# A change to a kernel

A Trainium2 kernel in raw Bass. Each change is traced through the code before it is run; then its result is given, and at the end why.

## The inputs

From the reference program:

~~~python
D_MODEL = 1024
BATCH = 1
SEQ = 512
DEPTH = 2
CHUNK = 64
N_MIXERS = 2
EPS = 1e-6
A_HEADS = 16
A_KV_HEADS = 4
A_GROUP = A_HEADS // A_KV_HEADS
A_HEAD_DIM = 64
A_WINDOW = 128
A_WIN_CHUNKS = A_WINDOW // CHUNK
A_BAND = A_WIN_CHUNKS * CHUNK
A_QKV_DIM = (A_HEADS + 2 * A_KV_HEADS) * A_HEAD_DIM
REL_BUCKETS = 32
REL_MAX_DIST = 128
B_HEADS = 4
B_KEY_DIM = D_MODEL // 2
B_VAL_DIM = D_MODEL
B_HK = B_KEY_DIM // B_HEADS
B_HV = B_VAL_DIM // B_HEADS
B_GATE_RANK = 16
B_GATE_NORM = 16.0
B_IN_DIM = 2 * B_KEY_DIM + 2 * B_VAL_DIM + B_GATE_RANK
D_FF = 2816
CONV_W = 3
N_A_LAYERS = (DEPTH + 1) // 2
N_B_LAYERS = DEPTH // 2
NEG = -1e30
kernel_name = "hybrid_swa_sink_gla_convffn"
_drawn_inputs = setup_inputs
def setup_inputs(seed: int = 0) -> dict:
    key = jax.random.key(seed)
    ks = jax.random.split(key, 20)
    f32 = jnp.float32
    nrm = lambda k, shape, scale: jax.random.normal(k, shape, f32) * scale
    return {
        "x": nrm(ks[0], (BATCH, SEQ, D_MODEL), 1.0),
        "mix_norm": 1.0 + nrm(ks[1], (DEPTH, D_MODEL), 0.05),
        "ffn_norm": 1.0 + nrm(ks[2], (DEPTH, D_MODEL), 0.05),
        "final_norm": 1.0 + nrm(ks[3], (D_MODEL,), 0.05),
        "rel_bias": nrm(ks[4], (REL_BUCKETS, A_HEADS), 0.5),
        "a_w_qkv": nrm(ks[5], (N_A_LAYERS, D_MODEL, A_QKV_DIM), D_MODEL ** -0.5),
        "a_sinks": nrm(ks[6], (N_A_LAYERS, A_HEADS), 0.5),
        "a_w_o": nrm(ks[7], (N_A_LAYERS, A_HEADS * A_HEAD_DIM, D_MODEL), (A_HEADS * A_HEAD_DIM) ** -0.5),
        "b_w_in": nrm(ks[8], (N_B_LAYERS, D_MODEL, B_IN_DIM), D_MODEL ** -0.5),
        "b_w_gate": nrm(ks[9], (N_B_LAYERS, B_GATE_RANK, B_KEY_DIM), B_GATE_RANK ** -0.5),
        "b_gate_bias": nrm(ks[10], (N_B_LAYERS, B_KEY_DIM), 0.1),
        "b_norm": 1.0 + nrm(ks[11], (N_B_LAYERS, B_HV), 0.05),
        "b_w_o": nrm(ks[12], (N_B_LAYERS, B_VAL_DIM, D_MODEL), B_VAL_DIM ** -0.5),
        "f_w_up": nrm(ks[13], (DEPTH, D_MODEL, 2 * D_FF), D_MODEL ** -0.5),
        "f_conv_w": nrm(ks[14], (DEPTH, CONV_W, D_FF), CONV_W ** -0.5),
        "f_conv_b": nrm(ks[15], (DEPTH, D_FF), 0.02),
        "f_w_down": nrm(ks[16], (DEPTH, D_FF, D_MODEL), D_FF ** -0.5),
    }
def setup_inputs(seed=0):
    import zlib
    import numpy as np
    out = dict(_drawn_inputs(seed))
    spreads = {}
    factors = {'a_sinks': 8.0, 'f_conv_b': 3.413}
    for name, (base, spread) in spreads.items():
        noise = np.random.default_rng([zlib.crc32(name.encode()), seed]).standard_normal(out[name].shape)
        drawn = base * np.exp(spread * noise) if base else spread * noise
        out[name] = __import__('jax').numpy.asarray(drawn.astype(out[name].dtype))
    for name, factor in factors.items():
        out[name] = (out[name] * factor).astype(out[name].dtype)
    return out
~~~

## The kernel

This version passes the check below. Parts that the changes do not touch are left out, as marked.

~~~python
from contextlib import ExitStack
import numpy as np
import concourse.bass as bass
from concourse import mybir
F32, F32R, U32 = mybir.dt.float32, mybir.dt.float32r, mybir.dt.uint32
ALU, ACT, AX = mybir.AluOpType, mybir.ActivationFunctionType, mybir.AxisListType
P = 128
T = 512
D = 1024
KT_D = D // P
FF = 2816
FT = FF // P
# ... lines 13 to 33 left out
B_V, B_Q, B_K, B_G, B_O = 64, 72, 76, 80, 88
# ... lines 35 to 49 left out
B4, B5, B6, B7 = 4, 5, 6, 7
SETS = ((4, 5, 6), (7, 0, 1))
def trunk(nc, xT, gains, w_qkv, sinks, rel_bias, w_o, w_bin, w_ga, w_gate, b_norm, w_bo, w_up, conv_w, conv_b,
          w_down0, w_down1, onehot, ident, causal, causal_pair, out, bias_rows):
    with ExitStack() as ctx:
        place_at = [-(-nc.sbuf_base // 64) * 64]
        def place(name, shape, dt=F32, at=None):
            size = 4 * int(np.prod(shape[1:]))
            if at is None and dt == F32R:
                place_at[0] += (PHASE - place_at[0]) % ROW
            offset = place_at[0] if at is None else at
            if at is None:
# ... lines 62 to 66 left out
        XH = place("XH", [P, KT_D, T], F32R)
        XL = place("XL", [P, KT_D, T], F32R)
# ... lines 69 to 84 left out
        GA = place("GA", [P, KT_D, P], F32R)
# ... lines 86 to 166 left out
        S = place("S", [P, NCH // 2, HV])
        SG = place("SG", [P, KT_D, T])
        y_at = place_at[0] + (PHASE - place_at[0]) % ROW
        YH = place("YH", [P, KT_D, T], F32R)
        YL = place("YL", [P, KT_D, T], F32R)
# ... lines 172 to 185 left out
        fifth = {A_O + 4: (fifth_raw_a, fifth_hi_a, fifth_lo_a), B_O + 4: (fifth_raw_b, fifth_hi_b, fifth_lo_b)}
        PS = ctx.enter_context(nc.psum_tensor("PS", [P, 8, T], F32))
        raw_landed = [sem(f"raw_landed{s}") for s in range(SLOTS)]
        hi_ready, lo_ready = sem("hi_ready"), sem("lo_ready")
        unit_done = sem("unit_done")
        unit_evac = sem("unit_evac")
# ... lines 192 to 196 left out
        xh_ready, xl_ready = sem("xh_ready"), sem("xl_ready")
# ... lines 198 to 211 left out
        gal_ready, ga_done, ga_ready = sem("gal_ready"), sem("ga_done"), sem("ga_ready")
# ... lines 213 to 230 left out
        down_done, x_taken = sem("down_done"), sem("x_taken")
# ... lines 232 to 250 left out
        def _(sp):
            def load(u, src):
                if u >= SLOTS:
                    sp.wait_ge(unit_done, u - SLOTS + 1)
# ... lines 255 to 258 left out
            def load_all(u0, src, first, n):
                with sp.Fori(first, n - SLOTS + 1, SLOTS) as i:
                    for s in range(SLOTS):
                        sp.wait_ge(unit_done, i + (u0 + s - SLOTS + 1))
# ... lines 263 to 269 left out
            def load_up(layer, chunk):
# ... lines 271 to 279 left out
                for r in (1, 2):
                    sp.wait_ge(unit_done, u0 + last - SLOTS + r)
                    load_21(n + r, "Z1")
                    load_21(n + r, "Z3")
                sp.wait_ge(unit_done, u0 + last)
                load_down(n, "W22")
            def load_round(n, src, next_unit):
# ... lines 287 to 300 left out
                if src is not None and r == 2:
# ... lines 302 to 305 left out
            def load_chunk(n0, src=None, next_unit=0):
                for n in range(n0, n0 + 4):
                    load_round(n, src, next_unit)
                if src is not None:
# ... lines 310 to 330 left out
            load_chunk(4, w_bin, B_V)
            load_all(B_V, w_bin, SLOTS, 24)
            for u in range(B_O, B_O + 4):
                load(u, w_bo[u - B_O])
# ... lines 335 to 337 left out
            load_fifth(B_O + 4, w_bo[4])
            for u in range(B_O + 5, UP1):
                load(u, w_bo[u - B_O])
# ... lines 341 to 357 left out
        def _(pe):
            mm = nc.tensor.matmul
            def product(s, bank, hi, lo, kbs, wkb, start=True, stop=True, part_ready=None, wh=None, wl=None):
                wh, wl = wh or WH[s], wl or WL[s]
                last = None
                for n, kb in enumerate(kbs):
                    if part_ready is not None:
                        pe.wait_ge(part_ready[0], part_ready[1] + kb + 1)
                    c = (wkb + n) * P
                    for w, x in ((wh, hi), (wh, lo), (wl, hi)):
                        last = mm(PS[:, bank], w[:, c:c + P], x[:, kb],
                                  start=start and n == 0 and w is wh and x is hi,
                                  stop=stop and n == len(kbs) - 1 and w is wl)
                return last
            def unit(u, s, hi, lo, bank=None, banks=4, evacuated=None, **kw):
                pe.wait_ge(lo_ready, u + 1)
                if evacuated is not None:
                    pe.wait_ge(*evacuated)
                elif not isinstance(u, int) or u >= 4:
                    pe.wait_ge(unit_evac, u - banks + 1)
                product(s, s if bank is None else bank, hi, lo, range(KT_D), 0, **kw).then_inc(unit_done, 1)
            def mean_square(st):
                if st == 0:
                    pe.wait_ge(ss_ready, KT_D)
                    mm(PS[:, B4], ONES, SS[:], start=True, stop=True).then_inc(ms_done, 1)
                    return
                pe.wait_ge(ssl_ready, st)
                mm(PS[:, B4], ONESR[:], SSH[:], start=True, stop=False)
                mm(PS[:, B4], ONESR[:], SSL[:], start=False, stop=True).then_inc(ms_done, 1)
            def after_down(n, s):
                if s == 0:
                    pe.wait_ge(x_taken, COUNT[n, "W12"])
                if s == 1:
                    pe.wait_ge(x_taken, COUNT[n, "Z4"])
            def up_phase(layer, st, chunk):
                u0 = UP[layer] + 2 * F0[chunk]
                for j in range(SLOTS):
                    if chunk == 0:
                        unit(u0 + j, j, XH, XL, part_ready=(xl_ready, KT_D * st))
                    else:
                        after_down(8 * layer + 3, j)
                        if j == 3:
                            pe.wait_ge(value_ready, FT * layer + F0[1])
                        unit(u0 + j, j, XH, XL)
# ... lines 402 to 404 left out
                with pe.Fori(1, PAIRS[chunk], 1) as i:
                    unit(4 * i + u0, 0, XH, XL)
                    unit(4 * i + (u0 + 1), 1, XH, XL, evacuated=(value_ready, 2 * i + (gated - 1)))
                    unit(4 * i + (u0 + 2), 2, XH, XL)
                    unit(4 * i + (u0 + 3), 3, XH, XL, evacuated=(value_ready, 2 * i + gated))
            def down_product(n, name, bank, start, ready=None):
                pe.wait_ge(down_lo[name], n + 1)
                x = BLOCK[name]
                for kb in range(PAIRS[n // 4 % 2]):
                    if ready is not None:
                        pe.wait_ge(al_ready, ready(kb))
                    c = slice(kb * P, (kb + 1) * P)
                    for w, act_part in ((DH[name], AH), (DH[name], AL), (DL[name], AH)):
                        last = mm(PS[:, bank, 0:TH], w[:, c], act_part[:, kb, x],
                                  start=start and kb == 0 and w is DH[name] and act_part is AH,
                                  stop=kb == PAIRS[n // 4 % 2] - 1 and w is DL[name],
                                  skip_group_check=not start)
                last.then_inc(down_done, 1)
            def z1(n, ready=None):
                if n % 4 == 0:
                    pe.wait_ge(unit_done, chunk_end(n))
# ... lines 426 to 434 left out
            def w12(n, ready=None):
                if n % 4 == 1:
                    pe.wait_ge(unit_evac, chunk_end(n) - 2)
# ... lines 438 to 479 left out
            product(0, 0, XH, XL, range(0, FIRST // P), 0, stop=False, part_ready=(xl_ready, 0))
            pe.wait_ge(lo_ready, 1)
            product(0, 0, XH, XL, range(FIRST // P, 8), FIRST // P, start=False, part_ready=(xl_ready, 0))\
                .then_inc(unit_done, 1)
            pe.wait_ge(rel_landed, 32)
            mm(PS[0:A_HEADS, B5, 0:REL], RB[0:32, :], HOT[0:32, :], start=True, stop=True).then_inc(tb_done, 1)
            unit(1, 1, XH, XL)
            pe.wait_ge(lo_ready, 3)
            product(2, 2, XH, XL, range(0, 4), 0, stop=False)
            pe.wait_ge(onesr_ready, 1)
            mean_square(0)
            product(2, 2, XH, XL, range(4, 8), 4, start=False).then_inc(unit_done, 1)
            unit(3, 3, XH, XL)
            unit(4, 0, XH, XL)
            pe.wait_ge(consts, 16 * CONSTS)
            pe.wait_ge(unit_evac, A_V + 2)
# ... lines 496 to 502 left out
            unit(5, 1, XH, XL)
            def scores(k):
# ... lines 505 to 511 left out
                if p == 0:
                    pe.wait_ge(unit_evac, A_Q + 2 * g + 2)
                for j in range(2):
                    for half in range(2):
# ... lines 516 to 518 left out
                        last = mm(PS[:, B4 + k % 2, c:c + P], q, keys[:, first:first + P], start=True, stop=True)
                last.then_inc(scores_done, 1)
            def turn_probs(k):
                pe.wait_ge(p_ready, k + 1)
                if k >= 1:
                    pe.wait_ge(pt_ready, k)
                for i in range(4):
                    last = nc.tensor.transpose(PS[:, B6, i * P:(i + 1) * P], PB[:, k % 2, i], IDENT[:])
                last.then_inc(pt_done, 1)
            def values(k):
                g, p = divmod(k, 4)
                pe.wait_ge(pt_ready, k + 1)
                if k >= 1:
                    pe.wait_ge(ol_ready, k)
                for j in range(2):
                    for half in range(2):
                        last = mm(PS[64 * half:64 * half + 64, B7, j * P:(j + 1) * P],
                                  V[:, 1 - j if p else 0, p, g * HD:(g + 1) * HD], PT[:, k % 2, 2 * j + half],
                                  start=True, stop=True)
                last.then_inc(pv_done, 1)
            def out_part(u, kbs, hi, lo, start, stop):
                return product(u % 4, u % 4, hi, lo, kbs, kbs[0], start=start, stop=stop)
            for k in range(16):
                g, p = divmod(k, 4)
                if g < 3:
                    u = A_Q + 2 + k // 2
                    if k % 2 == 0:
                        pe.wait_ge(lo_ready, u + 1)
                        pe.wait_ge(unit_evac, u - 3)
                    last = out_part(u, range(4 * (k % 2), 4 * (k % 2) + 4), XH, XL, k % 2 == 0, k % 2 == 1)
                    if k % 2 == 1:
                        last.then_inc(unit_done, 1)
                else:
                    u = A_O + p
                    pe.wait_ge(lo_ready, u + 1)
                    pe.wait_ge(unit_evac, u - 3)
                    pe.wait_ge(ol_ready, 8)
                    out_part(u, range(0, 4), OH, OL, True, False)
                scores(k)
                if k >= 2:
                    turn_probs(k - 2)
                if k >= 3:
                    values(k - 3)
            pe.wait_ge(ol_ready, 12)
            out_part(A_O, range(4, 6), OH, OL, False, False)
            turn_probs(14)
            values(13)
            out_part(A_O + 1, range(4, 6), OH, OL, False, False)
            turn_probs(15)
            values(14)
            out_part(A_O + 2, range(4, 6), OH, OL, False, False)
            values(15)
            out_part(A_O + 3, range(4, 6), OH, OL, False, False)
            pe.wait_ge(ol_ready, 16)
            for u in range(A_O, A_O + 4):
                out_part(u, range(6, 8), OH, OL, False, True).then_inc(unit_done, 1)
            unit(A_O + 4, 0, OH, OL, wh=fifth[A_O + 4][1], wl=fifth[A_O + 4][2])
            for u in range(A_O + 5, A_O + 8):
                unit(u, u % 4, OH, OL)
            up_phase(0, 1, 0)
            down_phase(0, 0)
            w22(3)
# ... lines 581 to 593 stand in the diff
                    pe.wait_ge(wgr_ready, 2)
                if t >= 2:
                    pe.wait_ge(gk_ready, t - 1)
                mm(PS[:, B6 + t % 2], GAT[:, t * P:(t + 1) * P], WGR[:], start=True, stop=True).then_inc(z_done, 1)
            def cumulate(h):
                pe.wait_ge(gk_ready, 4)
                if h >= 2:
                    pe.wait_ge(e_ready, h - 1)
                for t in range(4):
                    last = mm(PS[:, B6 + h % 2, t * P:(t + 1) * P], GK[:, t, h * HK:(h + 1) * HK], CAUSAL[:],
                              start=True, stop=True)
                last.then_inc(cum_done, 1)
            def turn_values(j):
                pe.wait_ge(unit_evac, B_V + j + 1)
                if j == 0:
                    pe.wait_ge(std_ready, 3)
                if j == 1:
                    pe.wait_ge(ga_ready, 1)
                if j >= 2:
                    pe.wait_ge(vv_ready, j - 1)
                for t in range(4):
                    last = nc.tensor.transpose(PS[:, B4 + j % 2, t * P:(t + 1) * P],
                                               VTT[:, j % 2, t * P:(t + 1) * P], IDENT[:])
# ... lines 617 to 631 stand in the diff
                pe.wait_ge(kd_ready, h + 1)
                pe.wait_ge(ku_ready, h + 1)
                if h == 0:
                    pe.wait_ge(vv_ready, 8)
                if h >= 2:
                    pe.wait_ge(hstd_ready, h - 1)
                for p in range(4):
                    c = slice(p * P, (p + 1) * P)
                    mm(PS[:, B4, c], EN[:, h, c], EP[:, h, c], start=True, stop=True)
                    first, second = slice(p * P, p * P + CHUNK), slice(p * P + CHUNK, (p + 1) * P)
                    last = mm(PS[0:CHUNK, B4, second], EU[:, h, first], EP[:, h, second], start=True, stop=True)
                last.then_inc(a_done, 1)
            def head_keys(h):
                pe.wait_ge(carried, 2 * h + 1)
                for p in range(4):
                    c = slice(p * P, (p + 1) * P)
                    last = nc.tensor.transpose(PS[:, B5, c], EU[:, h, c], IDENT[:])
                last.then_inc(kut_done, 1)
            def state_updates(h):
                pe.wait_ge(kut_ready, h + 1)
                if h == 0:
                    pe.wait_ge(e_ready, 4)
                for p in range(3):
                    mm(PS[:, B6 + p // 2, (p % 2) * HV:(p % 2 + 1) * HV], KUT[:, p],
                       VV[:, p, h * HV:(h + 1) * HV], start=True, stop=True).then_inc(u_done, 1)
            def outputs(h):
                pe.wait_ge(am_ready, h + 1)
                pe.wait_ge(st_ready, 3 * (h + 1))
                pe.wait_ge(carried, 2 * h + 2)
                for vt in range(2):
                    v0 = h * HV + vt * P
                    if h >= 1:
                        pe.wait_ge(o_ready, 2 * (h - 1) + vt + 1)
                    for p in range(4):
                        c = slice(p * P, (p + 1) * P)
                        last = mm(PS[:, 2 + vt, c], VV[:, p, v0:v0 + P], AM[:, h % 2, p], start=True, stop=p == 0)
                        if p:
                            last = mm(PS[:, 2 + vt, c], S[:, p, vt * P:(vt + 1) * P], EP[:, h, c],
                                      start=False, stop=True)
                    last.then_inc(o_done, 1)
            def head_square(h):
                pe.wait_ge(hsum_ready, h + 1)
                if h < 3:
                    pe.wait_ge(am_ready, h + 2)
                mm(PS[:, B4], ONES, SQ[:, 0], start=True, stop=True).then_inc(hms_done, 1)
            for h in range(BH):
                head_scores(h)
                u = B_G + 2 * h
                if h == 0:
                    pe.wait_ge(unit_evac, B_G)
                unit(u, u % 4, XH, XL, bank=0, banks=2)
                head_keys(h)
                if h >= 1:
                    head_square(h - 1)
                pe.wait_ge(lo_ready, u + 2)
                pe.wait_ge(unit_evac, u)
                product((u + 1) % 4, 1, XH, XL, range(0, 4), 0, stop=False)
                state_updates(h)
                product((u + 1) % 4, 1, XH, XL, range(4, 8), 4, start=False).then_inc(unit_done, 1)
                outputs(h)
            for u in range(B_O, B_O + 4):
                pe.wait_ge(lo_ready, u + 1)
# ... lines 694 to 703 stand in the diff
            for u in range(B_O, B_O + 4):
                pe.wait_ge(yl_ready, 8)
                out_part(u, range(6, 8), YH, YL, False, True).then_inc(unit_done, 1)
            unit(B_O + 4, 0, YH, YL, wh=fifth[B_O + 4][1], wl=fifth[B_O + 4][2])
            for u in range(B_O + 5, B_O + 8):
                unit(u, u % 4, YH, YL)
            up_phase(1, 3, 0)
            down_phase(1, 0)
            w22(11)
            up_phase(1, 3, 1)
            down_phase(1, 1)
            def sums(half):
                pe.wait_ge(ss_ready, KT_D * 5 - 2)
                pe.wait_ge(sq_ready, KT_D * 5 - 1 + half)
                pe.wait_ge(last_sq_ready, half + 1)
                for j in range(2):
                    tokens = slice((2 * half + j) * P, (2 * half + j + 1) * P)
                    for i, squares in enumerate((SS, SQ[:, 0], SQ[:, 1])):
                        last = mm(PS[:, END_BANKS[half][0], j:j + 1], squares[:, tokens], ONES[:, 0:1],
                                  start=i == 0, stop=i == 2)
                last.then_inc(ms_done, 1)
            def spread(half):
                for j in range(2):
                    t = 2 * half + j
                    pe.wait_ge(diag_ready, t + 1)
                    last = mm(PS[:, END_BANKS[half][1], j * P:(j + 1) * P], ONES, STD[:, t * P:(t + 1) * P],
                              start=True, stop=True)
                last.then_inc(r_spread, 1)
            sums(0)
            w22(15)
            spread(0)
            sums(1)
            spread(1)
        @block.scalar
        def _(act):
            A = nc.scalar.activation
            def unit_hi(u, s, landed):
                act.wait_ge(raw_landed[s], landed)
                nc.scalar.copy(WH[s][:], WRAW[s][:]).then_inc(hi_ready, 1)
            def hi_unit(u):
                if u in fifth:
                    act.wait_ge(raw_landed[0], 16 * (u // 4) + 16)
                    nc.scalar.copy(fifth[u][1][:], fifth[u][0][:]).then_inc(hi_ready, 1)
                else:
                    unit_hi(u, u % 4, 16 * (u // 4) + 16)
            def after_wait(m):
                return slice(m, m + 1) if isinstance(m, int) else bass.ds(act.snap(m), 1)
            def x_hi(st, m):
                A(XH[:, m:m + 1, :], X[:, m:m + 1, :], ACT.Copy, scale=GAIN[:, st, m:m + 1]).then_inc(xh_ready, 1)
            def x_square(st, m):
                if KT_D * st + m >= 2:
                    act.wait_ge(ss_ready, m + (KT_D * st - 1))
                A(SQ[:, m % 2], X[:, m], ACT.Square).then_inc(sq_ready, 1)
            def x_tile(st, m, m_even=None):
                par = m % 2 if m_even is None else m_even
                if not isinstance(m, int) or KT_D * st + m >= 2:
                    act.wait_ge(ss_ready, m + (KT_D * st - 1))
                tile = after_wait(m)
                if st < 4:
                    A(XH[:, tile, :], X[:, tile, :], ACT.Copy, scale=GAIN[:, st, tile]).then_inc(xh_ready, 1)
                A(SQ[:, par:par + 1, :], X[:, tile, :], ACT.Square).then_inc(sq_ready, 1)
# ... lines 765 to 770 left out
            def gate_conv(layer, m, par):
                act.wait_ge(unit_evac, 2 * m + (UP[layer] + 2))
# ... lines 773 to 786 left out
            def weight_hi(n, name):
# ... lines 788 to 793 left out
                if name == "Z3" and n % 4 == 0:
                    act.wait_ge(unit_done, chunk_end(n))
# ... lines 796 to 840 left out
            def down_round(n, st, next_unit):
                r = n % 4
                whole = st is not None and r
# ... lines 844 to 858 left out
                elif next_unit is not None:
                    hi_unit(next_unit)
                    hi_unit(next_unit + 1)
            def ffn(layer, st):
                u0, n = UP[layer], 8 * layer
                for j in range(2):
                    act.wait_ge(unit_evac, u0 - 1 + j)
# ... lines 866 to 874 left out
                for r in range(4):
                    down_round(n + 4 + r, st + 1, None if layer else B_V)
                if layer == 0:
                    act.wait_ge(x_taken, COUNT[7, "W12"])
                    x_tile(st + 1, 6)
                    hi_unit(B_V + 2)
# ... lines 881 to 901 left out
            for m in range(2, KT_D):
# ... lines 903 to 907 left out
                if m == 5:
                    act.wait_ge(tb_done, 1)
                    nc.scalar.copy(TB[0:A_HEADS, :], PS[0:A_HEADS, B5, 0:REL]).then_inc(tb_ready, 1)
# ... lines 911 to 934 left out
            for g in range(KV):
                if g % 2 == 0:
                    act.wait_ge(unit_evac, g // 2 + 1)
# ... lines 938 to 941 left out
            for bank, tiles in ((B5, V[:, 0, 0:2]), (B6, V[:, 0, 2:4]), (B7, V[:, 1, 1:3]), (B4, V[:, 1, 3:4])):
# ... lines 943 to 952 left out
                A(ES[:, k % 2], SM[:, k % 2], ACT.Exp).then_inc(exp_done, 1)
            def probs_copy(k):
                act.wait_ge(pt_done, k + 1)
                if k >= 2:
                    act.wait_ge(pv_done, k - 1)
                nc.scalar.copy(PT[:, k % 2], PS[:, B6].rearrange("p (i c) -> p i c", i=4)).then_inc(pt_ready, 1)
            def o_view(k):
                return PS[:, B7, 0:2 * P].rearrange("p (j a q) -> p a j q", j=2, a=2)
            def o_tiles(t, k):
                g, p = divmod(k, 4)
                return t[:, 2 * g:2 * g + 2, p * P:(p + 1) * P].rearrange("p a (j q) -> p a j q", j=2)
            def o_hi(k):
                act.wait_ge(pv_done, k + 1)
                nc.scalar.copy(o_tiles(OH, k), o_view(k)).then_inc(oh_ready, 1)
            for k in range(16):
                g, p = divmod(k, 4)
                if k >= 2:
                    probs_copy(k - 2)
                if k >= 3:
                    o_hi(k - 3)
                softmax_exp(k)
                if k % 2 == 0 and k <= 8:
                    hi_unit(8 + k // 2)
                elif 9 <= k <= 12 and k != 10:
                    hi_unit(k + 3 if k > 9 else 13)
                elif k == 14:
                    hi_unit(A_O + 4)
            for k in range(14, 16):
                probs_copy(k)
                o_hi(k - 1)
            o_hi(15)
            for m in range(6):
                act.wait_ge(unit_evac, A_O + m + 1)
                x_tile(1, m)
                if m >= 1:
                    hi_unit(A_O + 4 + m)
            ffn(0, 1)
            std(2)
            def decays(h):
                act.wait_ge(cum_done, h + 1)
                nc.scalar.copy(EU[:, h], PS[:, B6 + h % 2]).then_inc(c_copied, 1)
                A(EP[:, h], PS[:, B6 + h % 2], ACT.Exp, scale=1.0 / GATE_NORM)
                A(EN[:, h], PS[:, B6 + h % 2], ACT.Exp, scale=-1.0 / GATE_NORM).then_inc(e_ready, 1)
                act.wait_ge(d_ready, h + 1)
                A(EU[:, h], EU[:, h], ACT.Exp, scale=1.0 / GATE_NORM)
                A(DEC[:, h], CL[:, h], ACT.Exp, scale=1.0 / GATE_NORM).then_inc(ln_ready, 1)
            def values_copy(j):
                act.wait_ge(vtt_done, j + 1)
                nc.scalar.copy(VV[:, :, j * P:(j + 1) * P], PS[:, B4 + j % 2].rearrange("p (t f) -> p t f", t=4))\
                   .then_inc(vv_ready, 1)
            def gates(t0):
                for t in (t0, t0 + 1):
                    act.wait_ge(z_done, t + 1)
                    A(GT[:, t, 0], PS[:, B6 + t % 2], ACT.Abs).then_inc(act_step, 1)
                for t in (t0, t0 + 1):
                    act.wait_ge(act_step, 3 * t0 + 2)
                    A(GT[:, t, 0], GT[:, t, 0], ACT.Exp, scale=-1.0).then_inc(act_step, 1)
                for t in (t0, t0 + 1):
                    act.wait_ge(act_step, 3 * t0 + 4)
                    A(GT[:, t, 1], GT[:, t, 0], ACT.Ln, bias=1.0).then_inc(act_step, 1)
            for j in range(16):
# ... lines 1014 to 1022 stand in the diff
                act.wait_ge(kut_done, h + 1)
                nc.scalar.copy(KUT[:], PS[:, B5].rearrange("p (i c) -> p i c", i=4)).then_inc(kut_ready, 1)
            def head_outputs(h):
                for vt, o in ((0, EN), (1, EU)):
                    act.wait_ge(o_done, 2 * h + vt + 1)
                    nc.scalar.copy(o[:, h], PS[:, 2 + vt]).then_inc(act_step, 1)
                    if h >= 1 and vt == 0:
                        act.wait_ge(hms_done, h)
                    A(SQ[:, vt], PS[:, 2 + vt], ACT.Square).then_inc(o_ready, 1)
            def head_std(h):
                act.wait_ge(hms_done, h + 1)
                if h >= 1:
                    act.wait_ge(y_ready, 2 * h)
                A(STD[:], PS[:, B4], ACT.Sqrt, bias=EPSC[:], scale=1.0 / HV).then_inc(hstd_ready, 1)
            def silu(j):
                act.wait_ge(unit_evac, B_G + j + 1)
                A(SG[:, j], SG[:, j], ACT.Silu).then_inc(sg_ready, 1)
            def head_hi(h):
                for vt in range(2):
                    act.wait_ge(y_ready, 2 * h + vt + 1)
                    nc.scalar.copy(YH[:, 2 * h + vt], (EN if vt == 0 else EU)[:, h]).then_inc(yh_ready, 1)
            for h in range(BH):
                u = B_G + 2 * h
                hi_unit(u + 3)
                if h >= 2:
                    head_hi(h - 2)
                silu(2 * h)
                head_keys(h)
                if h >= 1:
                    head_std(h - 1)
                hi_unit(u + 4)
                silu(2 * h + 1)
                head_outputs(h)
            head_hi(2)
            hi_unit(B_O + 3)
            head_std(3)
            head_hi(3)
            hi_unit(B_O + 4)
            for m in range(6):
                act.wait_ge(unit_evac, B_O + m + 1)
                x_tile(3, m)
                if m >= 1:
                    hi_unit(B_O + 4 + m)
            ffn(1, 3)
            A(WARM[:, 1:2], EPSC[:], ACT.Sqrt)
            for half in range(2):
                tokens = slice(half * TH, (half + 1) * TH)
                if half == 0:
                    act.wait_ge(ss_ready, KT_D * 5 - 3)
                act.wait_ge(x_taken, COUNT[15, ("Z4", "W12")[half]])
                A(SQ[:, 0, tokens], X[:, 6, tokens], ACT.Square).then_inc(sq_ready, 1)
                A(X[:, 6, tokens], X[:, 6, tokens], ACT.Copy, scale=GAIN[:, 4, 6:7]).then_inc(gained, 1)
                act.wait_ge(last_sq_ready, half + 1)
                A(X[:, 7, tokens], X[:, 7, tokens], ACT.Copy, scale=GAIN[:, 4, 7:8]).then_inc(gained, 1)
                act.wait_ge(ms_done, 5 + half)
                A(RMS[:, 2 * half:2 * half + 2], PS[:, END_BANKS[half][0], 0:2], ACT.Sqrt, bias=EPSC[:],
                  scale=1.0 / D).then_inc(std_ready, 1)
        @block.vector
        def _(dve):
            tt, stt, ts = nc.vector.tensor_tensor, nc.vector.scalar_tensor_tensor, nc.vector.tensor_scalar
            steps = [0]
# ... lines 1084 to 1087 left out
            def lo(u, s):
                dve.wait_ge(hi_ready, u + 1)
                tt(WL[s][:], WRAW[s][:], WH[s][:].bitcast(F32), ALU.subtract).then_inc(lo_ready, 1)
            def lo_unit(u):
                if u in fifth:
                    raw, high, low = fifth[u]
                    dve.wait_ge(hi_ready, u + 1)
                    tt(low[:], raw[:], high[:].bitcast(F32), ALU.subtract).then_inc(lo_ready, 1)
# ... lines 1096 to 1099 left out
            def x_lo(st, m):
                tile = tile_of(m)
                dve.wait_ge(xh_ready, m + (KT_D * st + 1))
                stt(XL[:, tile, :], X[:, tile, :], GAIN[:, st, tile], XH[:, tile, :].bitcast(F32),
                    ALU.mult, ALU.subtract).then_inc(xl_ready, 1)
            def x_add(u_last, m, bank, n=1):
                tile = tile_of(m)
                dve.wait_ge(unit_done, u_last + 1)
                tt(X[:, tile, :], PS[:, bank:bank + 1], X[:, tile, :], ALU.add).then_inc(unit_evac, n)
# ... lines 1109 to 1115 left out
            def evacuate_gate(layer, m, par):
                dve.wait_ge(unit_done, UP[layer] + 2 * m + 1)
                tt(GS[:, par, 2:T + 2], PS[:, 2 * par], R[:], ALU.mult).then_inc(unit_evac, 2)
# ... lines 1119 to 1127 left out
            def values(layer, m, par):
                dve.wait_ge(unit_done, UP[layer] + 2 * m + 2)
# ... lines 1130 to 1176 left out
            def sum_z4(n):
# ... lines 1178 to 1181 left out
                else:
                    dve.wait_ge(unit_done, chunk_end(n) - 1)
# ... lines 1184 to 1257 left out
            def down_rounds(n, st, next_unit):
# ... lines 1259 to 1301 left out
                if st is not None:
                    x_lo(st, 0)
                take_z1(m)
                if st is not None:
# ... lines 1306 to 1309 left out
                if st is not None:
                    x_lo(st, 3)
                take_z4(m)
                if next_unit is not None:
                    lo_unit(next_unit)
                if st is not None:
                    x_lo(st, 4)
                take_z3(m)
                if st is not None:
                    x_lo(st, 5)
                if next_unit is not None:
                    lo_unit(next_unit + 1)
            def ffn(layer, st):
# ... lines 1323 to 1337 left out
                down_rounds(n + 4, None if layer else st + 1, None if layer else B_V)
                if layer == 0:
# ... lines 1340 to 1343 left out
                    lo_unit(B_V + 2)
# ... lines 1345 to 1348 left out
            for m in range(KT_D):
# ... lines 1350 to 1352 left out
                if m == 1:
                    rest = slice(FIRST, D)
                    dve.wait_ge(hi_ready, 1)
                    tt(WL[0][:, rest], WRAW[0][:, rest], WH[0][:, rest].bitcast(F32), ALU.subtract).then_inc(lo_ready, 1)
# ... lines 1357 to 1364 left out
            for t in range(2):
                dve.wait_ge(unit_done, A_K + t + 1)
# ... lines 1367 to 1369 left out
                last.then_inc(unit_evac, 1)
                if t:
                    lo_unit(4)
            for t in range(2):
                dve.wait_ge(unit_done, A_V + t + 1)
                tt(VT[:, t], PS[:, 2 + t], R[:], ALU.mult).then_inc(unit_evac, 1)
                lo_unit(5 + t)
            def queries(u):
                dve.wait_ge(unit_done, u + 1)
                by_chunk = lambda t: t.rearrange("p (c q) -> p c q", q=CHUNK)
                a = CHUNK * (u % 2)
                tt(QT[:, (u - A_Q) // 2 % 2, :, a:a + CHUNK], by_chunk(PS[:, u % 4]), by_chunk(R[:]), ALU.mult)\
                    .then_inc(unit_evac, 1)
# ... lines 1383 to 1422 left out
                    o_lo(k - 3)
                if k % 2 == 0 and 2 <= k <= 10:
                    lo_unit(7 + k // 2)
                elif 11 <= k <= 13:
                    lo_unit(k + 2)
                if k >= 1:
                    softmax_divide(k - 1)
            softmax_divide(15)
            o_lo(13)
            lo_unit(A_O + 4)
            o_lo(14)
            o_lo(15)
            for m in range(6):
                x_add(A_O + m, m, m % 4)
                if m >= 2:
                    lo_unit(A_O + 3 + m)
                x_lo(1, m)
            ffn(0, 1)
            square_lo(2)
            inverse_rms(2)
            dve.wait_ge(ga_done, 1)
            dve.wait_ge(small_set, 3)
            link(tt(KS[:, 0], PS[:, B5], R[:], ALU.mult))
            for first in GA_ROWS:
                rows = slice(first, first + RANK)
                nc.vector.tensor_copy(GAT[rows, :], KS[rows, 0]).then_inc(gah_ready, 1)
            dve.wait_ge(gah_ready, 4)
            rows = slice(2 * LO, 2 * LO + RANK)
            tt(GAT[rows, :], KS[rows, 0], GAT[rows, :].bitcast(F32), ALU.subtract).then_inc(ga_ready, 1)
            def log_gates(t):
                dve.wait_ge(act_step, 3 * (t - t % 2) + t % 2 + 5)
                stt(GK[:, t], PS[:, B6 + t % 2], 0.0, GT[:, t, 1], ALU.min, ALU.subtract).then_inc(gk_ready, 1)
            def by_pair(decays):
                pairs = decays.rearrange("p (c j) -> p c j", j=2)
                return pairs[:, :, 0], pairs[:, :, 1]
            def to_last(h):
                dve.wait_ge(c_copied, h + 1)
                chunks = EU[:, h].rearrange("p (c t) -> p c t", t=CHUNK)
                link(nc.vector.tensor_copy(CL[:, h], chunks[:, :, CHUNK - 1]))
                tt(chunks, CL[:, h].unsqueeze(2).to_broadcast([P, NCH, CHUNK]), chunks, ALU.subtract).then_inc(d_ready, 1)
            for j in range(16):
                u = B_V + j
                dve.wait_ge(unit_done, u + 1)
                if j < 8:
                    if j >= 2:
                        dve.wait_ge(vtt_done, j - 1)
                    tt(VTT[:, j % 2], PS[:, j % 4], R[:], ALU.mult).then_inc(unit_evac, 1)
                elif j < 12:
                    h = j - 8
                    dve.wait_ge(epr_ready, h + 1)
                    stt(EP[:, h], PS[:, j % 4], B_SCALE, EP[:, h], ALU.mult, ALU.mult).then_inc(unit_evac, 1)
                else:
                    h = j - 12
                    if h >= 2:
                        dve.wait_ge(ku_ready, h - 1)
                    tt(KS[:, h % 2], PS[:, j % 4], R[:], ALU.mult).then_inc(unit_evac, 1)
                    dve.wait_ge(unit_evac, u + 1)
                    dve.wait_ge(ln_ready, h + 1)
                    tt(EN[:, h], KS[:, h % 2], EN[:, h], ALU.mult).then_inc(kd_ready, 1)
                    link(tt(DEC2[:, h], *by_pair(DEC[:, h]), ALU.mult))
                lo_unit(u + 3)
# ... lines 1484 to 1492 stand in the diff
                dve.wait_ge(a_done, h + 1)
                nc.vector.copy_predicated(AM[:, h % 2], CAUSAL2[:].bitcast(U32).unsqueeze(1).to_broadcast([P, 4, P]),
                                          PS[:, B4].rearrange("p (i c) -> p i c", i=4)).then_inc(am_ready, 1)
            def states(h):
                for p in range(3):
                    dve.wait_ge(u_done, 3 * h + max(p, 1) + 1)
                    u = PS[:, B6 + p // 2, (p % 2) * HV:(p % 2 + 1) * HV]
                    if p == 0:
                        nc.vector.tensor_copy(S[:, 1], u).then_inc(st_ready, 1)
                    else:
                        dve.wait_ge(st_ready, 3 * h + p)
                        stt(S[:, p + 1], S[:, p], DEC2[:, h, p:p + 1], u, ALU.mult, ALU.add).then_inc(st_ready, 1)
            def head_norm(h):
                dve.wait_ge(hstd_ready, h + 1)
                link(nc.vector.reciprocal(STD[:], STD[:]))
                for vt, o in ((0, EN), (1, EU)):
                    link(stt(o[:, h], o[:, h], BNORM[:, vt:vt + 1], STD[:], ALU.mult, ALU.mult))
                    dve.wait_ge(sg_ready, 2 * h + vt + 1)
                    tt(o[:, h], o[:, h], SG[:, 2 * h + vt], ALU.mult).then_inc(y_ready, 1)
            def head_lo(h):
                for vt, o in ((0, EN), (1, EU)):
                    dve.wait_ge(yh_ready, 2 * h + vt + 1)
                    tt(YL[:, 2 * h + vt], o[:, h], YH[:, 2 * h + vt].bitcast(F32), ALU.subtract).then_inc(yl_ready, 1)
            for h in range(BH):
                u = B_G + 2 * h
                mask(h)
                lo_unit(u + 3)
                if h >= 2:
                    head_lo(h - 2)
                dve.wait_ge(unit_done, u + 1)
                tt(SG[:, 2 * h], PS[:, 0], R[:], ALU.mult).then_inc(unit_evac, 1)
                states(h)
                dve.wait_ge(unit_done, u + 2)
                tt(SG[:, 2 * h + 1], PS[:, 1], R[:], ALU.mult).then_inc(unit_evac, 1)
                if h >= 1:
                    head_norm(h - 1)
                lo_unit(u + 4)
            head_lo(2)
            lo_unit(B_O + 3)
            head_norm(3)
            head_lo(3)
            lo_unit(B_O + 4)
            for m in range(6):
                x_add(B_O + m, m, m % 4)
                if m >= 2:
                    lo_unit(B_O + 3 + m)
                x_lo(3, m)
            ffn(1, 3)
            def last_square(half, behind):
                tokens = (t2, t1)[half]
                dve.wait_ge(x_taken, COUNT[15, behind])
                last = X[:, KT_D - 1, tokens]
                tt(SQ[:, 1, tokens], last, last, ALU.mult).then_inc(last_sq_ready, 1)
            def last_inverse(half):
                dve.wait_ge(std_ready, 5 + half)
                inverse = RMS[:, 2 * half:2 * half + 2]
                link(nc.vector.reciprocal(inverse, inverse))
                for t in (2 * half, 2 * half + 1):
                    ts(STD[:, t * P:(t + 1) * P], IDENT[:], RMS[:, t:t + 1], None, ALU.mult).then_inc(diag_ready, 1)
            def last_scale(half, tiles):
                tokens = (t2, t1)[half]
# ... lines 1554 to 1572 left out
        def _(pool):
# ... lines 1574 to 1578 left out
            def sum_square(st, m, par=None):
                par = m % 2 if par is None else par
# ... lines 1581 to 1630 left out
            link(nc.gpsimd.memset(GA[:].bitcast(F32), 0.0))
            pool.wait_ge(consts, 16 * CONSTS)
            link(nc.gpsimd.tensor_copy(GA[:, :, 0:RANK], GARAW[:]))
            link(nc.gpsimd.tensor_copy(GA[:, :, 2 * LO:2 * LO + RANK], GARAW[:]))
            link(nc.gpsimd.tensor_copy(GA[:, :, 3 * LO:3 * LO + RANK], GARAW[:]))
            nc.gpsimd.tensor_tensor(GA[:, :, LO:LO + RANK], GARAW[:], GA[:, :, 0:RANK].bitcast(F32), ALU.subtract)\
# ... lines 1637 to 1655 left out
            pool.wait_ge(ga_done, 1)
            nc.gpsimd.memset(AM[:], 0.0).then_inc(am_zero, 1)
            pool.wait_ge(am_zero, 1)
            for h in range(BH):
                pool.wait_ge(unit_evac, B_K + h + 1)
# ... lines 1661 to 1749 left out
~~~

## The check

Each version is built for the chip and then run in the instruction-level simulator with its race detector on. The run must end, and the outputs must be finite and agree with the reference within bounds. A version can fail by a data race, a semaphore race, a deadlock, NaN or inf, wrong values, a read of memory that it has not written, or a refusal by the build. The simulator fills memory that was never written with NaN and refuses most reads of bytes that still belong to an earlier tile. The race detector takes semaphore waits and drains, with what follows from them, as order. Queue order serves between TensorE's matmuls and transposes, except in the row-tile case below; on another engine it does not order a compute instruction's write after an earlier compute instruction's read, whatever the distance. It also counts as data races, when nothing orders them, two engines on one PSUM bank and 32-partition quadrant, reads included; two matmuls from different row tiles of one tiling mode into one bank and quadrant; and two Pool instructions in which different Q7 cores both read or both write the same 16 partitions, the cores being counted from each operand's start partition. A wait on an engine's compute instruction covers its earlier compute instructions. Most reads of SBUF or PSUM bytes last written under another tensor's name are refused, padding included.

## Change 1, to the kernel above

~~~diff
--- before.py
+++ after.py
@@ -581,13 +581,20 @@
             up_phase(0, 1, 1)
             down_phase(0, 1)
             w22(7)
+            def low_rank(kbs):
+                for kb in kbs:
+                    pe.wait_ge(xl_ready, 2 * KT_D + kb + 1)
+                    for x in (XH, XL):
+                        last = mm(PS[:, B5], GA[:, kb], x[:, kb], start=kb == 0 and x is XH,
+                                  stop=kb == KT_D - 1 and x is XL)
+                return last
             pe.wait_ge(gal_ready, 1)
-            for kb in range(KT_D):
-                pe.wait_ge(xl_ready, 2 * KT_D + kb + 1)
-                for x in (XH, XL):
-                    last = mm(PS[:, B5], GA[:, kb], x[:, kb], start=kb == 0 and x is XH,
-                              stop=kb == KT_D - 1 and x is XL)
-            last.then_inc(ga_done, 1)
+            low_rank(range(0, 6))
+            after_down(7, 0)
+            pe.wait_ge(lo_ready, B_V + 1)
+            pe.wait_ge(unit_evac, B_V - 3)
+            product(0, 0, XH, XL, range(0, 6), 0, stop=False)
+            low_rank(range(6, KT_D)).then_inc(ga_done, 1)
             def gate_logits(t):
                 if t == 0:
                     pe.wait_ge(ga_ready, 1)
@@ -617,15 +624,18 @@
                 last.then_inc(vtt_done, 1)
             for j in range(16):
                 after_down(7, j)
-                unit(B_V + j, j % 4, XH, XL)
                 if j == 0:
+                    pe.wait_ge(lo_ready, B_V + 1)
+                    product(0, 0, XH, XL, range(6, 8), 6, start=False).then_inc(unit_done, 1)
                     mean_square(2)
+                else:
+                    unit(B_V + j, j % 4, XH, XL)
                 if 2 <= j <= 3:
                     gate_logits(2 * j - 4)
                     gate_logits(2 * j - 3)
-                if j in (4, 6):
+                if j in (5, 7):
+                    cumulate(j - 5)
                     cumulate(j - 4)
-                    cumulate(j - 3)
                 if 2 <= j <= 9:
                     turn_values(j - 2)
             def head_scores(h):
@@ -694,10 +704,14 @@
                 if u == B_O:
                     pe.wait_ge(unit_evac, B_O)
                 if u == B_O + 2:
-                    head_square(3)
                     pe.wait_ge(o_ready, 8)
                 pe.wait_ge(yl_ready, 4)
-                out_part(u, range(0, 4), YH, YL, True, False)
+                if u == B_O + 2:
+                    out_part(u, range(0, 2), YH, YL, True, False)
+                    head_square(3)
+                    out_part(u, range(2, 4), YH, YL, False, False)
+                else:
+                    out_part(u, range(0, 4), YH, YL, True, False)
             for u in range(B_O, B_O + 4):
                 pe.wait_ge(yl_ready, 6)
                 out_part(u, range(4, 6), YH, YL, False, False)
@@ -1014,9 +1028,9 @@
                 hi_unit(B_V + j + 3)
                 if 2 <= j <= 3:
                     gates(2 * j - 4)
-                if j in (4, 6):
+                if j in (5, 7):
+                    decays(j - 5)
                     decays(j - 4)
-                    decays(j - 3)
                 if 2 <= j <= 9:
                     values_copy(j - 2)
             def head_keys(h):
@@ -1484,9 +1498,9 @@
                 if 2 <= j <= 3:
                     log_gates(2 * j - 4)
                     log_gates(2 * j - 3)
-                if j in (4, 6):
+                if j in (5, 7):
+                    to_last(j - 5)
                     to_last(j - 4)
-                    to_last(j - 3)
             def mask(h):
                 if h == 0:
                     dve.wait_ge(am_zero, 1)
~~~

### Trace

1. Hunks, in order.
 - PE, after `w22(7)`: the low-rank product (bank 5, GA, XH, XL, `gal_ready`, `xl_ready`, `ga_done`) splits into tiles 0-5 and 6-7. Between them go `after_down(7, 0)`, waits on `lo_ready` and `unit_evac`, and six tiles of unit B_V=64 in bank 0.
 - PE `j` loop: j=0 finishes tiles 6-7 of unit 64. `cumulate` (banks 6, 7) moves from j=4, 6 to j=5, 7.
 - PE output projection: `head_square(3)` (bank 4) moves between two halves of unit 90's first part (bank 2).
 - ACT: `decays` moves from j=4, 6 to j=5, 7.
 - DVE: `to_last` moves likewise.

2. Does the split low-rank product still sum the right terms? `start=kb == 0 and x is XH` holds only for the first matmul of the first call; `stop=kb == KT_D - 1 and x is XL` only for the last of the second. Each call returns its own `last`, and `.then_inc(ga_done, 1)` hangs on the second. The matmuls between target bank 0. By the Trainium skill's PSUM page a first matmul clears written bits only in its own 2 KiB bank, so bank 5's partial sum keeps its bits. The sum is unchanged.

3. Does unit 64 sum properly? First call: `product(0, 0, XH, XL, range(0, 6), 0, stop=False)`, columns c = 0..5·128, start at n=0 with `wh`, `hi`. Second: `range(6, 8), 6, start=False`, c = (6+n)·128 = 768, 896; stop on its last `wl` matmul. Each of the eight tiles meets its own weight column once. `unit_done` rises once, after the second call, so unit 64 still counts one.

4. Are the operands ready? WH[0] and WL[0]: `pe.wait_ge(lo_ready, B_V + 1)` = 65, and `lo` waits `hi_ready` before its subtraction. XL tiles 0-5: `low_rank(range(0, 6))` has waited up to `xl_ready` 16+6 = 22. `x_lo` waits `xh_ready`, so XH follows too. Tiles 6 and 7: `low_rank(range(6, KT_D))` waits 23 and 24 on PE before the j=0 call, which reads them. Every read lies behind a wait.

5. Is bank 0 free at the earlier write? The old code had `xl_ready` 24 in front of it; the new one has 22, `after_down(7, 0)` (that is `x_taken` ≥ `COUNT[7, "W12"]`) and `unit_evac` ≥ 61. Unit 60 is the last up unit in bank 0 if units run slot by slot, and 61 is its evacuation. For the down blocks, `up_phase(0, 1, 1)` writes bank 0 after `w22(3)` behind `after_down(8 * layer + 3, j)`, the same W12 count one chunk earlier; rounds 3 and 7 share the odd entry of `SETS`, (7, 0, 1). The assignment of blocks to banks and COUNT are in left-out lines. The printed lines make the W12 count the guard of bank 0 and Z4's the guard of bank 1, which j=1 still waits for by `after_down(7, j)`. Nothing printed reads bank 0 after that count until unit 64's evacuation, which waits `unit_done` 65.

6. Can the new PE waits lock? PE now needs `lo_ready` 65 and the W12 count before `ga_done`. On DVE, `lo_unit(next_unit)` stands after `take_z4` and ahead of `x_lo(st, 4)` and `x_lo(st, 5)`; PE has already waited for tile 5, so 65 is reached earlier on that same queue. ACT waits `x_taken, COUNT[7, "W12"]` before `x_tile(st + 1, 6)`, so tile 6 could never be ready without that count. The printed `ga_done` waiters are DVE after `inverse_rms(2)` and Pool before `memset(AM[:], 0.0)`. DVE reaches its wait after the takes, so no circle forms there. `mean_square(2)` stays after unit 64, behind `ssl_ready`.

7. Trace of j=4..8 with the moved blocks. At j=4 PE runs unit 68 and `turn_values(2)`; DVE and ACT no longer stop on the decays. At j=5 PE runs unit 69 (`lo_ready` 70 from DVE j=2, `unit_evac` 66 from DVE j=1), then `cumulate(0)`, `cumulate(1)` (`gk_ready` 4 from DVE j=3), then `turn_values(3)` (`unit_evac` 68 from DVE j=3, `vv_ready` 2 from ACT j=3). ACT j=5: `hi_unit(72)`, then `decays(0)`: `cum_done` 1, `c_copied`, then `d_ready` 1. DVE j=5: `unit_done` 70, `vtt_done` 4 from PE's `turn_values(3)`, `lo_unit(72)` with `hi_ready` 73 already given, then `to_last(0)` on `c_copied` 1. ACT proceeds to `decays(1)`, DVE to `to_last(1)`, and `values_copy(3)` follows. No one waits for an instruction behind its own partner.

8. j=7: PE unit 71 (`lo_ready` 72 from DVE j=4, `unit_evac` 68), then `cumulate(2)` on `e_ready` 1 and `cumulate(3)` on 2, both given at ACT j=5. `turn_values(5)` needs `vv_ready` 4, ACT j=5. DVE j=7 waits `vtt_done` 6, given by that call, then `hi_ready` 75 from ACT's `hi_unit(74)`, which precedes `decays(2)`. At j=8 DVE waits `epr_ready` 1; its increment is in left-out lines, but the inputs for heads 0-3 are all made by j=7 and the order over heads is kept. The move is also matched in all three engines: 5 and 7, with j-5 and j-4 giving 0,1 and 2,3.

9. Banks 6 and 7 at j=5: the logits there were read by ACT's `Abs` and by DVE's `stt` in `log_gates`. `gk_ready` 4 follows the DVE reads, and these wait for `act_step`, which follows the `Abs` reads. `cumulate(2)` onto bank 6 waits `e_ready` 1, after ACT's three reads of it; DVE's `to_last` reads EU, not PSUM. GK lives one trip longer, to j=7; the printed lines rewrite nothing named GK after `log_gates(3)`, though its placement is not printed.

10. Unit 90: `pe.wait_ge(o_ready, 8)` still precedes bank 2's first write, so ACT's `head_outputs(3)` reads are past. `out_part(u, range(0, 2), ..., True, False)` takes wkb 0; `range(2, 4)` takes wkb `kbs[0]` = 2 with start False. `head_square(3)` writes bank 4 between, a different bank, so the group survives. `hsum_ready` 4 depends on Pool and ACT's squares. PE had already waited `yl_ready` 4 at u=88, so the reorder adds no new need. Bank 4's earlier reads, `head_std(2)` on ACT and `mask(3)` on DVE, are closed: ACT issues `head_std(2)` before `head_outputs(3)`, whose `o_ready` covers it, and `outputs(3)` waited `am_ready` 4. DVE's `head_norm(3)` waits `hstd_ready` 4, reached after `hms_done` 4, and unit 91 needs `lo_ready` 92, which `lo_unit(B_O + 3)` gives before `head_norm(3)`.

11. Weighing. No printed line gives a fault. The riskiest new access is unit 64's early write to bank 0 while the tail of the down round is still running; it is closed by `after_down(7, 0)` with `pe.wait_ge(unit_evac, B_V - 3)`, the guard of bank 0 that the earlier chunk also uses alone. The remaining doubt sits in left-out lines: Pool's `epr_ready` loop and buffer placement. The forecast is a pass.

Verdict before the run: it passes the check (chance of passing: 90 in 100).

### Result

The version passed the check. It also gave the right result on a Trainium2 chip.

## Why change 1 passed

A near version failed with a data race:

~~~text
PsumBankConflict: PSUM bank conflict (core 0): PE WRITE(PS) and the earlier DVE READ(PS) both use PSUM bank 0, partitions 0-31, and nothing orders them: the earlier instruction is DVE instruction #572 and engine PE is only synchronized with DVE instructions through #570.
Prior Instruction I-8398 : DVE TensorTensor wait:S[x_taken]>=49 out=[dt.float32@X_89_set+3328:[[4096, 128], [1, 256]]] in=[dt.float32@X_89_set+3328:[[4096, 128], [1, 256]], dt.float32@PS_set:[[4096, 128], [1, 256]]] op=AluOpType.add  update:S[x_taken]++1
[cut]
~~~

From that version to this one:

~~~diff
--- before.py
+++ after.py
@@ -591,4 +591,5 @@
             pe.wait_ge(gal_ready, 1)
             low_rank(range(0, 6))
+            after_down(7, 0)
             pe.wait_ge(lo_ready, B_V + 1)
             pe.wait_ge(unit_evac, B_V - 3)
@@ -625,4 +626,5 @@
                 after_down(7, j)
                 if j == 0:
+                    pe.wait_ge(lo_ready, B_V + 1)
                     product(0, 0, XH, XL, range(6, 8), 6, start=False).then_inc(unit_done, 1)
                     mean_square(2)
~~~

The riskiest spot is unit 64's early start. `product(0, 0, XH, XL, range(0, 6), 0, stop=False)` now writes bank 0 before tiles 6 and 7 of the next input exist, while DVE is still adding down-product blocks from PSUM into X. `after_down(7, 0)`, a wait on `x_taken` for `COUNT[7, "W12"]`, keeps it right.

The near version lacks that line ahead of the product; its loop's `after_down(7, j)` comes only later. Its message names a PE write to bank 0 against DVE #572, a TensorTensor add reading `PS` and raising `x_taken`, with PE synchronized only through #570. The X offset 3328 is 6·512+256: the second token half of tile 6, so #572 is likely the W12 add. `xl_ready` 22 covers tiles 0-5 only, and `unit_evac` 61 counts up-unit evacuations, not down blocks. The old order had the W12 wait before unit 64's first matmul.

The rule is the message's and the PSUM page's: two engines on one bank and quadrant need an order. The second added wait, `lo_ready` 65, repeats one already met and protects nothing new.

The other moves hold: bank 5's sum is untouched by bank 0 matmuls, and cumulate, decays and to_last move together.

The trace in hindsight. The forecast was right. Step 5 decided it: it named `after_down(7, 0)` as bank 0's guard, and the near version's conflict on that bank confirms it. Recounting `xl_ready` 22 to 24, `lo_ready` 65, 70 and 72, `unit_evac` 61, 66 and 68, and `vtt_done` 4 and 6 agrees with the code. 

Step 5 rested on left-out lines for which block uses bank 0 and for the values of COUNT; its use of `SETS` was a guess. Step 8 left `epr_ready` to unprinted lines and step 9 GK's placement. The pass settles these for the simulator, and the run on the chip gave the right result.

To carry over. When a matmul group is started earlier in a bank that another engine is still draining, check that the wait on that drain's own counter moves ahead of the first write. Operand-ready counts and evacuation counts of other products do not cover it when they are raised before that drain.
